# A change to a kernel

A Trainium2 kernel in raw Bass. Each change is traced through the code before it is run; then its result is given, and at the end why.

## The inputs

From the reference program:

~~~python
D_MODEL = 1024
BATCH = 1
SEQ = 1024
DEPTH = 1
GLA_HEADS = 4
GLA_DK = 64
GLA_DV = 128
GLA_KEY_W = GLA_HEADS * GLA_DK
GLA_VAL_W = GLA_HEADS * GLA_DV
GLA_GATE_RANK = 16
GLA_GATE_NORMALIZER = 16.0
GLA_CHUNK = 64
POOL_GROUPS = 4
POOL_WINDOWS = (2, 4, 8, 16)
POOL_W = D_MODEL // 2
POOL_GW = POOL_W // POOL_GROUPS
IN_WIDTHS = (GLA_KEY_W, GLA_KEY_W, GLA_VAL_W, GLA_VAL_W, GLA_GATE_RANK, POOL_W, D_MODEL, D_MODEL)
D_IN = sum(IN_WIDTHS)
N_GROUPS = 4
EXPERTS_PER_GROUP = 8
N_EXPERTS = N_GROUPS * EXPERTS_PER_GROUP
TOP_K_IN_GROUP = 2
D_EXPERT = 256
MOE_BLOCK = 128
NORM_EPS = 1e-6
MIX_WIDTH = D_MODEL
CONV_WIDTH = MIX_WIDTH // 2
ATTN_HEADS = 8
HEAD_DIM = (MIX_WIDTH - CONV_WIDTH) // ATTN_HEADS
ATTN_WIDTH = ATTN_HEADS * HEAD_DIM
CONV_K = 3
DILATED_CONFIGS = ((128, 1), (512, 4), (2048, 16))
Q_BLOCK = 128
NUM_BUCKETS = 32
MAX_DISTANCE = 1024
EPS = 1e-6
NEG = -1e30
_drawn_inputs = setup_inputs
def setup_inputs(seed=0):
    out = dict(first_inputs(seed))
    for name, value in second_inputs(seed + 1).items():
        if name != "x":
            out[name + "_2"] = value
    return out
def setup_inputs(seed=0):
    import zlib
    import numpy as np
    out = dict(_drawn_inputs(seed))
    spreads = {}
    factors = {'b_router_group': 7.763,
     'b_router_expert': 3.416,
     'conv_b_2': 8.0,
     'q_norm_w_2': 8.0,
     'k_norm_w_2': 8.0,
     'rel_bias_2': 3.091}
    for name, (base, spread) in spreads.items():
        noise = np.random.default_rng([zlib.crc32(name.encode()), seed]).standard_normal(out[name].shape)
        drawn = base * np.exp(spread * noise) if base else spread * noise
        out[name] = __import__('jax').numpy.asarray(drawn.astype(out[name].dtype))
    for name, factor in factors.items():
        out[name] = (out[name] * factor).astype(out[name].dtype)
    return out
~~~

## The kernel

This version passes the check below. Parts that the changes do not touch are left out, as marked.

~~~python
import numpy as np
import concourse.bass as bass
from concourse import mybir
F32 = mybir.dt.float32
F32R = mybir.dt.float32r
BF16 = mybir.dt.bfloat16
I32 = mybir.dt.int32
U32 = mybir.dt.uint32
ALU = mybir.AluOpType
ACTF = mybir.ActivationFunctionType
AX_X = mybir.AxisListType.X
P = 128
T = 1024
D = 1024
NT = T // P
# ... lines 16 to 24 left out
NU = 64
TERMS = ((0, 0), (0, 1), (1, 0))
def constants():
    p = np.arange(P)
    c = {}
    c["ident"] = np.eye(P, dtype=np.float32)
    same = (p[:, None] // 64) == (p[None, :] // 64)
    c["cumtri"] = (same & (p[:, None] <= p[None, :])).astype(np.float32)
    c["blk"] = (same / 64.0).astype(np.float32)
    c["upper"] = (p[:, None] < p[None, :]).astype(np.float32)
    c["ones"] = np.ones((P, P), np.float32)
    inv = np.zeros((4, 16), np.float32)
    for g in range(4):
        inv[g] = 1.0 / np.minimum(np.arange(16) + 1.0, float(2 << g))
    c["inv"] = np.broadcast_to(inv.reshape(1, 64), (P, 64))
    c["iota"] = np.broadcast_to(np.arange(P, dtype=np.float32), (P, P))
    c["base"] = np.broadcast_to(np.arange(32, dtype=np.float32) * 128.0, (P, 32))
    n = np.arange(16)
    c["tok"] = (1.0 + p[:, None] + 128.0 * (n // 2)[None, :] + 1024.0 * (n % 2)[None, :]).astype(np.float32)
    order = ["ident", "cumtri", "blk", "upper", "ones", "inv", "iota", "base", "tok"]
    at, n = {}, 0
    for k in order:
        at[k] = (n, c[k].shape[1])
        n += c[k].shape[1]
    table = np.concatenate([np.ascontiguousarray(c[k], dtype=np.float32) for k in order], axis=1)
    mask = (same & (p[:, None] <= p[None, :])).astype(np.int32)
    def bucket(rel):
        n = np.abs(rel)
        nf = np.maximum(n, 1).astype(np.float32)
        large = 8 + (np.log(nf / np.float32(8)) / np.float32(np.log(1024 / 8)) * np.float32(8)).astype(np.int32)
        return np.where(rel > 0, 16, 0) + np.where(n < 8, n, np.minimum(large, 15))
    da = np.arange(NGA) - 191
    m = np.arange(NGB) - 255
    mult = np.concatenate([(np.abs(da) <= 64).astype(int), (np.abs(m) <= 64).astype(int) + (m % 4 == 0)])
    off = np.concatenate([da, 4 * m])
    onehot = (bucket(off)[None, :] == np.arange(32)[:, None]).astype(np.float32)
    extra = np.where(mult == 0, NEG, np.log(np.maximum(mult, 1))).astype(np.float32)
    back = np.concatenate([np.arange(NGA)[::-1], NGA + np.arange(NGB)[::-1]])
    onehot, extra = onehot[:, back].copy(), extra[back]
    extra = np.broadcast_to(extra, (8, NGA + NGB)).copy()
    return at, table, mask, onehot, extra
def fa(ap, dims):
    return bass.AP(ap.tensor, ap.offset, [list(ap.ap[0])] + [list(d) for d in dims])
def flat(ap):
    return ap.rearrange("p b n -> p (b n)")
class Mute:
    def call(self, *a, **kw):
        return self
    matmul = transpose = activation = tensor_tensor = tensor_scalar = scalar_tensor_tensor = tensor_copy = call
    memset = reciprocal = copy_predicated = max = max_index = tensor_reduce = tensor_tensor_reduce = call
    dma_start = indirect_dma_start = then_inc = wait_ge = call
class Count:
    def __init__(self, nc, name, step):
        self.sem = nc.alloc_semaphore(name)
        self.step, self.n, self.value = step, 0, {}
class Tile:
    def __init__(self, k, name, pieces, slot, raw, hi, lo, after):
        tag = "_".join(str(x) for x in name)
        self.name, self.pieces, self.sem, self.after = name, pieces, f"w{slot}", after
        self.landed = (self.sem, (name, len(pieces) - 1))
        self.kk = max(p[1] for p in pieces)
        self.cc = max(p[3] for p in pieces)
        self.raw, self.hi, self.lo = raw, hi, lo
class Kernel:
    def __init__(self, nc, a, out, at):
        self.nc, self.a, self.out, self.ct = nc, a, out, at
        self.base = (nc.sbuf_base + 31) // 32 * 32
        self.count = {}
        self.dry = True
        self.ps = nc.alloc_psum_tensor("ps", [P, 8, 512], F32)
# ... lines 95 to 101 stand in the diff
        block_one(self)
        experts(self)
        block_two(self)
    def sb(self, name, shape, dt, off):
        return self.nc.alloc_sbuf_tensor_at(name, shape, dt, offset=self.base + off)
    def dram(self, name, shape, dt=F32):
        return self.nc.dram_tensor(name, shape, dt).ap()
    def cs(self, name):
        n, m = self.ct[name]
        return self.cst[:, n:n + m]
    def hit(self, name, key=None, step=1):
        if name not in self.count:
            self.count[name] = Count(self.nc, name, step)
        c = self.count[name]
        c.n += step
        if self.dry:
            c.value[key] = c.n
        assert key is None or c.value[key] == c.n, (name, key)
        return c.sem, step
    def dma(self, name, key=None):
        return self.hit(name, key, 16)
    def at(self, name, key=None):
        if self.dry:
            return None, 0
        return self.count[name].sem, self.count[name].value[key]
    def newest(self, name):
        return self.count[name].sem, self.count[name].n
    def counted(self):
        self.dry = False
        for c in self.count.values():
            c.n = 0
    def bank(self, key, n=0):
        if key not in self.banks:
            while self.nbank % 8 + n > 8 or any(self.nbank % 8 + j in self.kept for j in range(n)):
                self.nbank += 1
            self.put(key, self.nbank % 8, n)
            self.nbank += n
        return self.banks[key]
    def put(self, key, b, n):
        if key not in self.banks:
            self.banks[key] = b
            self.had[key] = list(dict.fromkeys(x for x in self.holder[b:b + n] if x is not None))
            self.holder[b:b + n] = [key] * n
        return self.banks[key]
    def emptied(self, key):
        if self.dry:
            return []
        return [self.at(*self.empties[x]) if x in self.empties else
                self.at("act_emptied" if x in self.count["act_emptied"].value else "dve_emptied", x) for x in self.had[key]]
    def add_tile(self, name, pieces, slot, raw, hi, lo, after=None):
        self.tile[name] = Tile(self, name, pieces, slot, raw, hi, lo, after)
def col_tile(w, c0, width=256):
    src = w[:, c0:c0 + width].rearrange("(k p) n -> p k n", p=P)
    return [(0, src.shape[1], 0, width, src)]
def part_bufs(k, name, raw, hi, lo):
    return ([k.sb(f"{name}_raw{i}", [P, 8, 256], F32, o) for i, o in enumerate(raw)],
            [k.sb(f"{name}_hi{i}", [P, 8, 256], F32R, o) for i, o in enumerate(hi)],
            [k.sb(f"{name}_lo{i}", [P, 8, 256], F32R, o) for i, o in enumerate(lo)])
def part_views(k, name, places):
    first = min(places)
    t = k.sb(name, [P, (max(places) - first) // 4 + 2048], F32R, first)
    return [fa(t[:, (x - first) // 4:(x - first) // 4 + 1], [(256, 8), (1, 256)]) for x in places]
def both(a, b, c):
    return bass.AP(a.tensor, a.offset + 256 * c, [list(a.ap[0]), [b.offset - a.offset, 2], [1, 256]])
def constants_and_vectors(k):
    sb = k.sb
    ncst = k.a["c_table"].shape[1]
    k.cst = sb("cst", [P, ncst], F32, 0)
    o = 4 * ncst
    k.cmask = sb("cmask", [P, P], I32, o)
    k.upb = sb("upb", [P, P], BF16, o + 512)
    k.oneb = sb("oneb", [P, P], BF16, o + 768)
# ... lines 174 to 192 left out
def block_one(k):
# ... lines 194 to 245 left out
    after = [("full", ends[19])] + [("full", ends[20])] * 3
# ... lines 247 to 254 left out
    k.rank = sb("rank", [P, NT, 2], F32, pers + 576)
# ... lines 256 to 266 left out
    k.brb = sb("brb", [P, 36], F32, pers + 1280)
# ... lines 268 to 277 left out
    k.L = rt("L", [P, NT, 32])
# ... lines 279 to 287 left out
    k.Mb = rt("Mb", [P, NT, 32], BF16)
    k.Cb = rt("Cb", [P, NT + 1, 32], BF16)
# ... lines 290 to 468 left out
def tensor_idle(k, pe, name, count, bank=None):
    key = ("idle", name)
    bk = k.bank(key, 1) if bank is None else k.put(key, bank, 1)
    k.empties[key] = ("idled", name)
    for t in k.emptied(key):
        pe.wait_ge(*t)
    for _ in range(count):
        ins = pe.matmul(k.ps[:, bk, 0:P], k.ident, k.ident, start=True, stop=True)
    ins.then_inc(*k.hit("idled", name))
# ... lines 478 to 615 left out
def tensor_gla(k, pe):
    def rows(c, i):
        key = ("r", c, i)
        if i == 0:
            pe.wait_ge(*k.at("w_lo", ("A", 15 + c)))
        k.put(key, (2 * i + c) % 3 if i < 2 else c, 1)
        for t in k.emptied(key):
            pe.wait_ge(*t)
        product_tokens(k, pe, key, ("A", 15 + c), lambda x, d: k.H1[x][:, d, i * P:(i + 1) * P]).then_inc(*k.hit("full", key))
# ... lines 625 to 631 left out
    rows(0, 0)
    tensor_scores(k, pe, 0)
    for i in range(NT):
        if i == 0 or i == NT - 2:
            rows(0, i + 1)
        if i < 2 or i == NT - 1:
            rows(1, i)
# ... lines 639 to 650 left out
def tensor_pool(k, pe, g):
    key = ("pm", g)
    bk = k.put(key, (0, 2, 4, 0)[g], 2)
    for t in k.emptied(key):
        pe.wait_ge(*t)
    pe.wait_ge(*k.at("gate_vector", ("pooled", g)))
    for half in range(2):
        ins = pe.matmul(k.ps[:, bk + half, :], k.poolw[:, g, :], k.uT[g][:, 16 + half * 512:528 + half * 512], start=True, stop=True)
    ins.then_inc(*k.hit("full", key))
def tensor_scores(k, pe, i):
    key = ("st", i)
    sb_ = k.put(key, 3, 2)
    for t in k.emptied(key):
        pe.wait_ge(*t)
    for h in range(4):
        hp, hl = h // 2, h % 2
        ins = pe.matmul(k.ps[:, sb_ + hl, hp * P:(hp + 1) * P], k.kT[hl * 64:hl * 64 + 64, hp, i * P:(i + 1) * P],
                        k.qT[hl * 64:hl * 64 + 64, hp, i * P:(i + 1) * P], start=True, stop=True)
    ins.then_inc(*k.hit("full", key))
def tensor_gla_out(k, pe, i):
    key = ("o", i)
    ob = k.put(key, 5, 2)
    for t in k.emptied(key):
        pe.wait_ge(*t)
    pe.wait_ge(*k.at("dve_emptied", ("st", i)))
    pe.wait_ge(*k.at("state_made", ("state", 2 * i + 1)))
    for h in range(4):
        hp, p0 = h // 2, (h % 2) * 64
        bk, col = ob + h % 2, (h // 2) * P
        pe.matmul(k.ps[:, bk, col:col + P], k.STm[i % 2][:, h, :], k.vt[:, i, h * P:(h + 1) * P], start=True, stop=False,
                  skip_group_check=True)
        for cc in range(2):
            c = 2 * i + cc
            if c == 0:
                continue
            ins = pe.matmul(k.ps[cc * 64:cc * 64 + 64, bk, col:col + P], k.qT[p0:p0 + 64, hp, c * 64:c * 64 + 64],
                            k.Sx[p0:p0 + 64, hp, c, :], start=False, stop=(cc == 1), skip_group_check=True)
    ins.then_inc(*k.hit("full", key))
def tensor_gla_turn(k, pe, i):
    key = ("ot", i)
    tb = k.put(key, 7, 1)
    for t in k.emptied(key):
        pe.wait_ge(*t)
    pe.wait_ge(*k.at("dve_emptied", ("o", i)))
    for h in range(4):
        ins = pe.transpose(k.ps[:, tb, h * P:(h + 1) * P], k.osc[i % 2][:, h * P:(h + 1) * P], k.ident)
    ins.then_inc(*k.hit("full", key))
def last_half(name, h):
    return (name, 7) if h else (name, 7, "first")
def tensor_branches(k, pe):
    k.nbank = 2
    for tt in range(4):
        name = ("A", 17 + tt)
        pe.wait_ge(*k.at("w_lo", name))
        for mm in range(2):
            m = 2 * tt + mm
            for t in k.bank(("bg", m), 2) * 0 or k.emptied(("bg", m)):
                pe.wait_ge(*t)
            for h in range(2):
                if m == 0:
                    pe.wait_ge(*k.at("dve_emptied", ("ot", 4 * h + 3)))
                ins = product_channels(k, pe, ("bg", m), name, mm * P, (k.ohi, k.olo), 4, parts=((512 * h, 512),))
            ins.then_inc(*k.hit("full", ("bg", m)))
            if m == 0:
                pe.wait_ge(*k.at("dve_emptied", ("pm", 3)))
            for t in k.bank(("bp", m), 2) * 0 or k.emptied(("bp", m)):
                pe.wait_ge(*t)
            if m < 7:
                product_channels(k, pe, ("bp", m), name, mm * P, (k.mhi, k.mlo), 4, k0=4).then_inc(*k.hit("full", ("bp", m)))
            else:
# ... lines 721 to 726 stand in the diff
        for n in ((1, 2) if tt == 2 else (tt,)):
            pe.wait_ge(*k.at("w_lo", ("O", n)))
        for t in k.bank(key, 1) * 0 or k.emptied(key):
            pe.wait_ge(*t)
        def lhs(x, c):
            if tt == 0 and x == 0 and (i == 0 or (i == 4 and c == 7)):
                pe.wait_ge(*k.at("lo_made", last_half("merged_lo", i // 4) if c == 7 else ("merged_lo", c)))
            return (k.ghi, k.glo)[x][:, c, i * P:(i + 1) * P]
        if tt == 2:
            ins = product_pair(k, pe, key, (("O", 1), ("O", 2)), lhs)
        else:
            ins = product_tokens(k, pe, key, ("O", tt), lhs)
        ins.then_inc(*k.hit("full", key))
    keep = [k.bank((x,), 1) for x in ("lg", "rk", "rows")]
    for x in ("lg", "rk", "rows"):
        for t in k.emptied((x,)):
            pe.wait_ge(*t)
    lb, rb, tb = keep
    k.kept = set(keep)
# ... lines 746 to 754 stand in the diff
            ins = pe.matmul(k.ps[:, tb, 0:NE], k.rowhot[:, i % 2, j, :], k.rowval[:, i % 2, j, :],
                            start=(i == 0 and j == 0), stop=(i == NT - 1 and j == 1))
        ins.then_inc(*k.hit("rows_added", i))
    for i in range(NT):
        out_proj(i, 0)
    for i in range(NT + 1):
        if i < NT:
            out_proj(i, 2)
        if 2 <= i < NT:
            rank(i - 2)
        if i > 0:
            key = ("h2", i - 1)
            bk = k.bank(key, 2)
            for t in k.emptied(key):
                pe.wait_ge(*t)
            for c in range(KC):
                if i == NT and c == 0:
                    pe.wait_ge(*k.at("scaled", "h2_half"))
                elif c == (4 if i == NT else 0):
                    pe.wait_ge(*k.at("scaled", ("h2_scaled", i - 1)))
                ins = pe.transpose(k.ps[:, bk + c // 4, (c % 4) * P:(c % 4 + 1) * P], k.h2[(i - 1) % 2][:, c * P:(c + 1) * P], k.ident)
                if i == NT and c == 3:
                    ins.then_inc(*k.hit("full", "h2_half"))
# ... lines 778 to 800 stand in the diff
    k.kept = set()
def tensor_turn_rows(k, pe, s, bk=0):
    v = k.xg[s][:].rearrange("p (d c) -> p c d", c=KC)
    for c in range(KC):
        ins = pe.transpose(k.ps[:, bk + c // 4, (c % 4) * P:(c % 4 + 1) * P], v[:, c, :], k.ident)
    return ins
def tensor_up(k, pe, q, s, parts):
    for c in range(KC):
        for j, (x, w) in enumerate(TERMS):
            ins = pe.matmul(k.ps[:, 2 + q, s * 256:s * 256 + 256], k.xT[q][x][:, c, :], parts[w][:, c, :],
                            start=(c == 0 and j == 0), stop=(c == KC - 1 and j == 2))
    return ins
def ya_out(e):
    return f"ya{e % 3}_out"
def tensor_turn_act(k, pe, q):
    v = k.sgm[q][:].rearrange("p (f j) -> p j f", j=2)
    for j in range(2):
        ins = pe.transpose(k.ps[:, 4, j * P:(j + 1) * P], v[:, j, :], k.ident)
    return ins
def tensor_down(k, pe, q, parts):
    wv = [x[:].rearrange("p (j h q) n -> p j h (q n)", j=2, h=2) for x in parts]
    for half in range(2):
        for f in range(2):
            for j, (x, w) in enumerate(TERMS):
                ins = pe.matmul(k.ps[:, 5 + half, :], k.aT[q][x][:, f, :], wv[w][:, f, half, :],
                                start=(f == 0 and j == 0), stop=(f == 1 and j == 2))
    return ins
def tensor_experts(k, pe):
    def turn(e):
        pe.wait_ge(*k.at(f"xg{e % 3}_in", e))
        if e > 0:
            pe.wait_ge(*k.at("xT_lo", e - 1))
        tensor_turn_rows(k, pe, e % 3).then_inc(*k.hit("xg_turned", e))
    def first_gate():
        t = k.tile["g", 0]
        pe.wait_ge(*k.at("xT_hi", 0))
        pe.wait_ge(*k.at("w_lo", t.name))
        for j, (x, w) in enumerate(TERMS):
            if j == 2:
                pe.wait_ge(*k.at("xT_lo", 0))
            for c in range(KC):
                ins = pe.matmul(k.ps[:, 2, 0:256], k.xT[0][x][:, c, :], (t.hi, t.lo)[w][:, c, :], start=(j == 0 and c == 0), stop=(j == 2 and c == KC - 1))
        return ins
    def up(e):
        q = e % 2
        if e > 0:
            pe.wait_ge(*k.at("xT_lo", e))
        if e >= 2:
            pe.wait_ge(*k.at("gated", e - 2))
        for s, kind in enumerate("gu"):
            t = k.tile[kind, e]
            pe.wait_ge(*k.at("w_lo", t.name))
            ins = first_gate() if t.name == ("g", 0) else tensor_up(k, pe, q, s, (t.hi, t.lo))
            ins.then_inc(*k.hit("e_used", t.name))
            if s == 0 and e < NE - 1:
                turn(e + 1)
    def turn_act(e):
        pe.wait_ge(*k.at("gated", e))
        if e > 0:
            pe.wait_ge(*k.at("aT_lo", e - 1))
        tensor_turn_act(k, pe, e % 2).then_inc(*k.hit("act_turned", e))
    def down(e):
        t = k.tile["d", e]
        pe.wait_ge(*k.at("aT_lo", e))
        if e > 0:
            pe.wait_ge(*k.at("ya_first", e - 1))
            pe.wait_ge(*k.at("ya_second", e - 1))
        pe.wait_ge(*k.at("w_lo", t.name))
        tensor_down(k, pe, e % 2, (t.hi, t.lo)).then_inc(*k.hit("e_used", t.name))
    pe.wait_ge(*k.at("dve_emptied", ("rows",)))
    pe.wait_ge(*k.at("rows_vector", "overflow_known"))
    tensor_idle(k, pe, "gather", 36, 7)
    turn(0)
    tensor_idle(k, pe, "rows", 5, 7)
# ... lines 875 to 993 left out
def tensor_head_scores(k, pe, u):
# ... lines 995 to 1002 left out
    for p0, s, qv in sides:
        pe.matmul(k.ps[:, s, 0:256], qv, k.kx[ch][p0:p0 + 64, blk * P:blk * P + 256], start=True, stop=True, tile_position=(p0, 0), skip_group_check=True)
    if blk == 0:
        pe.wait_ge(*k.at(*k.keys_sorted[ch]))
    for r in range(4):
        for side, (p0, s, qv) in enumerate(sides):
            ins = pe.matmul(k.ps[32 * r:32 * r + 32, s, 256:512], qv[:, 32 * r:32 * r + 32], k.kr[ch][p0:p0 + 64, r, :],
                            start=True, stop=True, tile_position=(p0, 32 * r), skip_group_check=True)
# ... lines 1011 to 1017 left out
def tensor_attention(k, pe):
    ps = k.ps
# ... lines 1020 to 1027 left out
    def out(u):
# ... lines 1029 to 1038 left out
        for c in range(2):
            vv = k.va[:, blk + c, h * 64:h * 64 + 64] if blk + c < 8 else k.va8[:, h * 64:h * 64 + 64]
            pe.matmul(o_, k.PT[sl][:, c * P:(c + 1) * P], vv, start=(c == 0), stop=False, skip_group_check=True)
        for c in range(2):
            for r in range(4):
                ins = pe.matmul(ps[32 * r:32 * r + 32, ob, h * 64:h * 64 + 64],
                                k.PT[sl][:, (2 + c) * P + 32 * r:(2 + c) * P + 32 * r + 32], k.vc[:, 2 * r + c, h * 64:h * 64 + 64],
                                start=False, stop=(c == 1), tile_position=(0, 32 * r), skip_group_check=True)
# ... lines 1047 to 1203 left out
def scalar_gla(k, act):
    def rows(c, i):
        key = ("r", c, i)
        act.wait_ge(*k.at("full", key))
        if i >= 4:
            act.wait_ge(*k.at("dve_emptied", ("o", i - 4)))
        elif i >= 2:
            act.wait_ge(*k.at("sg0_out", 14))
        dst, src = (k.rg[i % 4][:], k.ps[:, k.bank(key), :]) if 2 <= i < NT - 1 else (k.rg[i % 4][:, 256 - c * 256:512 - c * 256], k.ps[:, k.bank(key), 0:256])
        act.activation(dst, src, ACTF.Silu).then_inc(*k.hit("act_emptied", key))
    rows(0, 0)
    for i in range(NT):
        if i == 0 or i == NT - 2:
            rows(0, i + 1)
        if i < 2 or i == NT - 1:
            rows(1, i)
        if 1 <= i < NT - 2:
            rows(1, i + 1)
# ... lines 1222 to 1301 left out
def scalar_experts(k, act):
# ... lines 1303 to 1328 left out
    act.wait_ge(*k.at("route_vector", ("routed", NT - 1)))
# ... lines 1330 to 1501 left out
def rstd(k, dve, s, scale, key):
    dve.tensor_scalar(s, s, scale, EPS, ALU.mult, ALU.add).then_inc(*k.hit("vector_step"))
    dve.wait_ge(*k.newest("vector_step"))
    dve.reciprocal(s, s).then_inc(*k.hit("inverted", key))
def vector_norm1(k, dve):
# ... lines 1507 to 1534 left out
    dve.tensor_copy(k.upb[:], k.cs("upper")).then_inc(*k.hit("vector_made", ("rank_tables", 0)))
    dve.tensor_copy(k.oneb[:], k.cs("ones")).then_inc(*k.hit("vector_made", ("rank_tables", 1)))
# ... lines 1537 to 1541 left out
def vector_pool_sums(k, dve, g):
    def V(ins):
        ins.then_inc(*k.hit("vector_step"))
        dve.wait_ge(*k.newest("vector_step"))
# ... lines 1546 to 1674 left out
    m = fa(k.cmask[:], [(0, 2), (1, P)])
    for hl in range(2):
        ins = dve.copy_predicated(k.STm[i % 2][:].rearrange("p (a l) t -> p l a t", l=2)[:, hl], m,
                                  k.ps[:, sb_ + hl, 0:256].rearrange("p (h t) -> p h t", h=2))
    ins.then_inc(*k.hit("dve_emptied", ("st", i)))
def vector_gla_out(k, dve, i):
    dve.wait_ge(*k.at("squared", ("o_squared", (i, 3))))
    rstd(k, dve, k.stat[:, 16 + 4 * i:20 + 4 * i], 1.0 / P, ("o_inverse", i))
    dve.wait_ge(*k.at("rooted", ("o_root", i)))
    dve.wait_ge(*k.at("r_gained", i))
    ob = k.bank(("o", i))
    for h in range(4):
        ins = dve.scalar_tensor_tensor(k.osc[i % 2][:, h * P:(h + 1) * P], k.ps[:, ob + h % 2, (h // 2) * P:(h // 2 + 1) * P],
                                       k.stat[:, 16 + 4 * i + h:17 + 4 * i + h], k.rg[i % 4][:, h * P:(h + 1) * P], ALU.mult, ALU.mult)
    ins.then_inc(*k.hit("dve_emptied", ("o", i)))
def vector_split_o(k, dve, i):
    dve.wait_ge(*k.at("hi_made", ("o_hi", i)))
    src = k.ps[:, k.bank(("ot", i)), :].rearrange("p (h t) -> p h t", h=4)
    dve.tensor_tensor(k.olo[:, :, i * P:(i + 1) * P], src, k.ohi[:, :, i * P:(i + 1) * P], ALU.subtract).then_inc(*k.hit("dve_emptied", ("ot", i)))
def vector_branches(k, dve):
    for tt in range(4):
        rest_tile(k, dve, ("A", 18 + tt) if tt < 3 else ("O", 0))
        for mm in range(2):
            m = 2 * tt + mm
            s1, s2 = k.sg[0][m % 2], k.sg[1][m % 2]
            dve.wait_ge(*k.at("full", ("bg", m)))
            dve.wait_ge(*k.at(f"sgl0{m % 2}_in", m))
            by = k.bank(("bg", m))
            dve.tensor_tensor(s1[:], s1[:], flat(k.ps[:, by:by + 2, :]), ALU.mult).then_inc(*k.hit("dve_emptied", ("bg", m)))
            if m == 7:
                vector_last_merge(k, dve, s1, s2)
                continue
            dve.wait_ge(*k.at("full", ("bp", m)))
            dve.wait_ge(*k.at(f"sgl1{m % 2}_in", m))
            bp = k.bank(("bp", m))
            dve.tensor_tensor(s2[:], s2[:], flat(k.ps[:, bp:bp + 2, :]), ALU.mult).then_inc(*k.hit("dve_emptied", ("bp", m)))
            dve.wait_ge(*k.at("dve_emptied", ("bp", m)))
            dve.tensor_tensor(s1[:], s1[:], s2[:], ALU.add).then_inc(*k.hit("merged", ("merged", m)))
            dve.wait_ge(*k.at("hi_made", ("merged_hi", m)))
            dve.tensor_tensor(k.glo[:, m, :], s1[:], k.ghi[:, m, :], ALU.subtract).then_inc(*k.hit("lo_made", ("merged_lo", m)))
def vector_last_merge(k, dve, s1, s2):
    def low(h):
        t = slice(512 * h, 512 * h + 512)
        dve.wait_ge(*k.at("hi_made", last_half("merged_hi", h)))
        dve.tensor_tensor(k.glo[:, 7, t], s1[:, t], k.ghi[:, 7, t], ALU.subtract).then_inc(*k.hit("lo_made", last_half("merged_lo", h)))
    dve.wait_ge(*k.at("sgl11_in", 7))
    bp = k.bank(("bp", 7))
    for h in range(2):
        t = slice(512 * h, 512 * h + 512)
        dve.wait_ge(*k.at("full", last_half("bp", h)))
        dve.tensor_tensor(s2[:, t], s2[:, t], k.ps[:, bp + h, :], ALU.mult).then_inc(*k.hit("dve_emptied", last_half("bp", h)))
        dve.wait_ge(*k.at("dve_emptied", last_half("bp", h)))
        dve.tensor_tensor(s1[:, t], s1[:, t], s2[:, t], ALU.add).then_inc(*k.hit("merged", last_half("merged", h)))
        low(h)
def vector_out(k, dve):
    def take(i, tt):
        key = ("op", i, tt)
        dve.wait_ge(*k.at("full", key))
        if tt == 0:
            dve.wait_ge(*k.at(f"x{i}", "res"))
        c0, n = (256, 512) if tt == 2 else (256 * tt, 256)
        dst = k.x1[:, i, c0:c0 + n]
        dve.tensor_tensor(dst, dst, k.ps[:, k.bank(key), 0:n], ALU.add).then_inc(*k.hit("dve_emptied", key))
    for i in range(NT):
        take(i, 0)
        if i % 2 and i < 6:
            rest_tile(k, dve, ("O", 1 + i // 2))
    dve.memset(k.G8[:], -3.0e38).then_inc(*k.hit("vector_step"))
    dve.memset(k.Cb[:, 0, :], 0.0).then_inc(*k.hit("vector_step"))
    dve.wait_ge(*k.newest("vector_step"))
# ... lines 1745 to 1751 stand in the diff
        if i < NT:
            take(i, 3)
            dve.wait_ge(*k.at("squared", ("h2_squared", i)))
            if i == NT - 1:
                s = k.stat[:, 48 + i:49 + i]
                dve.wait_ge(*k.at("squared", "h2_part"))
                dve.tensor_scalar(s, s, k.stat[:, 49 + i:50 + i], EPS, ALU.add, ALU.add).then_inc(*k.hit("vector_step"))
                dve.wait_ge(*k.newest("vector_step"))
                dve.reciprocal(s, s).then_inc(*k.hit("inverted", ("h2_inverse", i)))
            else:
                rstd(k, dve, k.stat[:, 48 + i:49 + i], 1.0 / D, ("h2_inverse", i))
            dve.wait_ge(*k.at("rooted", ("h2_root", i)))
            if i == 0:
                dve.wait_ge(*k.at("router_in", 2))
            for c0, c1, key in (((0, 512, "h2_half"), (512, D, ("h2_scaled", i))) if i == NT - 1 else ((0, D, ("h2_scaled", i)),)):
                dve.scalar_tensor_tensor(k.h2[i % 2][:, c0:c1], k.x1[:, i, c0:c1], k.stat[:, 48 + i:49 + i], k.g2b[:, c0:c1], ALU.mult,
# ... lines 1768 to 1773 stand in the diff
        ins.then_inc(*k.hit("vector_step"))
        dve.wait_ge(*k.newest("vector_step"))
    L, G8, M8, X8, ohg, es = k.L, k.G8, k.M8, k.X8, k.ohg, k.es
# ... lines 1777 to 1783 stand in the diff
    V(dve.tensor_tensor(ohg[:, i, :], k.cs("iota")[:, 0:4], fa(X8[:, i, 0:1], [(0, 4)]), ALU.is_equal))
    V(dve.tensor_tensor(k.eg[:], L[:, i, :].rearrange("p (g e) -> p g e", g=4), fa(ohg[:, i, :], [(1, 4), (0, 8)]), ALU.mult))
    V(dve.tensor_reduce(es[:, i, :], k.eg[:].rearrange("p g e -> p e g"), AX_X, ALU.add))
    V(dve.max(k.m8[:, i, :], es[:, i, :]))
    dve.tensor_tensor(k.w12[:, 1, i:i + 1], k.m8[:, i, 1:2], k.m8[:, i, 0:1], ALU.subtract).then_inc(*k.hit("vector_step"))
    V(dve.max_index(k.x8[:, i, :], k.m8[:, i, :], es[:, i, :]))
    V(dve.scalar_tensor_tensor(k.exp[:, i, :], fa(X8[:, i, 0:1], [(0, 2)]), 8.0, k.x8[:, i, 0:2], ALU.mult, ALU.add))
    V(dve.tensor_tensor(k.O[:, i, :, :], fa(k.cs("iota")[:, 0:1], [(0, 2), (1, 32)]), fa(k.exp[:, i, 0:1], [(1, 2), (0, 32)]), ALU.is_equal))
    dve.tensor_tensor(k.Mb[:, i, :], k.O[:, i, 0, :], k.O[:, i, 1, :], ALU.add).then_inc(*k.hit("route_vector", ("routed", i)))
    dve.wait_ge(*k.at("route_vector", ("routed", i)))
    if i >= 2:
        dve.wait_ge(*k.at("rows_added", i - 2))
    dve.tensor_tensor(k.rowval[:, i % 2, :, :], k.O[:, i, :, :], fa(k.cs("tok")[:, 2 * i:2 * i + 1], [(1, 2), (0, 32)]),
                      ALU.mult).then_inc(*k.hit("vector_step"))
    dve.tensor_tensor(k.Cb[:, i + 1, :], k.Cb[:, i, :], k.Mb[:, i, :], ALU.add).then_inc(
        *(k.hit("rows_vector", "counted") if i == NT - 1 else k.hit("route_vector", ("added", i))))
    if i < NT - 1:
        dve.wait_ge(*k.at("route_vector", ("added", i)))
def vector_rank(k, dve, i):
# ... lines 1803 to 1809 stand in the diff
    if i >= 2:
        dve.wait_ge(*k.at("rows_added", i - 2))
    dve.tensor_scalar(k.rowhot[:, i % 2, 0, :], k.cs("iota"), k.rank[:, i, 0:1], None, ALU.is_equal).then_inc(*k.hit("vector_step"))
    dve.tensor_scalar(k.rowhot[:, i % 2, 1, :], k.cs("iota"), k.rank[:, i, 1:2], None, ALU.is_equal).then_inc(*k.hit("rows_vector", ("row_onehot", i)))
def vector_rows(k, dve):
    def put(ins):
        ins.then_inc(*k.hit("vector_step"))
        return k.newest("vector_step")
    v = k.ps[:, k.bank(("rows",)), 0:NE]
    dve.wait_ge(*k.at("rows_added", NT - 1))
    put(dve.tensor_scalar(k.rv[:], v, float(T - 1), None, ALU.add))
    put(dve.tensor_scalar(k.none_i[:], v, 0.0, float(NOROW), ALU.is_equal, ALU.mult))
    dve.wait_ge(*put(dve.tensor_scalar(k.none_f[:], v, 0.0, float(NOROW), ALU.is_equal, ALU.mult)))
    dve.wait_ge(*put(dve.tensor_scalar(k.rtok[:], k.rv[:], T - 1, None, ALU.bitwise_and)))
    dve.tensor_copy(k.row3[:, 0:3], k.rtok[:, 0:3]).then_inc(*k.hit("rows_vector", "first_rows"))
    dve.tensor_tensor(k.rowi[:, 0:NE], k.rtok[:], k.none_i[:], ALU.add).then_inc(*k.hit("rows_vector", "gather_rows"))
    dve.scalar_tensor_tensor(k.rowy[:, 0:NE], v, -1.0, k.none_f[:], ALU.add, ALU.add).then_inc(*k.hit("dve_emptied", ("rows",)))
    tot = k.ps[:, k.bank(("rk",)), 256:288]
    dve.wait_ge(*k.at("ranked", "totals"))
    dve.wait_ge(*put(dve.tensor_tensor(k.ovn[:], fa(tot[0:1, :], [(1, 32), (0, 8)]),
                                       fa(k.cst[0:1, k.ct["base"][0] + 1:k.ct["base"][0] + 9], [(0, 32), (1, 8)]), ALU.is_gt)))
    dve.wait_ge(*put(dve.tensor_reduce(k.bf[:, 0:1], flat(k.ovn[:]), AX_X, ALU.add)))
    dve.tensor_copy(k.ovi[:, 16:17], k.bf[:, 0:1]).then_inc(*k.hit("rows_vector", "count_known"))
    dve.tensor_copy(k.total[:], tot).then_inc(*k.hit("rows_vector", "overflow_known"))
def vector_overflow_rows(k, dve):
    def put(ins):
        ins.then_inc(*k.hit("o_step"))
        return k.newest("o_step")
    def V(ins):
        dve.wait_ge(*put(ins))
    sc, ct = k.sc, k.ct
    put(dve.memset(sc[0][:], 0.0))
    put(dve.memset(sc[1][:], 0.0))
    V(dve.tensor_tensor(k.ovk[:], fa(k.total[:], [(1, 32), (0, 8)]),
                        fa(k.cst[:, ct["base"][0] + 1:ct["base"][0] + 9], [(0, 32), (1, 8)]), ALU.is_gt))
    V(dve.tensor_reduce(k.obs[:], k.ovk[:], AX_X, ALU.add))
    V(dve.tensor_copy(sc[0][:, 32:64], k.obs[:]))
    cur = 0
    for s in range(5):
        V(dve.tensor_tensor(sc[1 - cur][:, 32:64], sc[cur][:, 32:64], sc[cur][:, 32 - (1 << s):64 - (1 << s)], ALU.add))
        cur = 1 - cur
    incl = sc[cur]
    V(dve.tensor_tensor(k.obs[:], incl[:, 32:64], k.obs[:], ALU.subtract))
    V(dve.tensor_scalar(k.obs[:], k.obs[:], P * 1.0, -1.0 * P, ALU.mult, ALU.add))
    rank, exp = (x[:].rearrange("p i j -> p (i j)") for x in (k.rank, k.exp))
    V(dve.tensor_tensor(k.tmp[:], fa(k.cs("iota")[:, 0:1], [(0, 16), (1, 32)]), fa(exp[:, 0:1], [(1, 16), (0, 32)]), ALU.is_equal))
    V(dve.tensor_tensor(k.tmp[:], k.tmp[:], fa(k.obs[:, 0:1], [(0, 16), (1, 32)]), ALU.mult))
    V(dve.tensor_reduce(k.ofs[:], k.tmp[:], AX_X, ALU.add))
    V(dve.tensor_tensor(k.ofs[:], k.ofs[:], rank, ALU.add))
    V(dve.tensor_scalar(k.ofs[:], k.ofs[:], -1.0 * P * NOV, None, ALU.add))
    V(dve.scalar_tensor_tensor(k.ofs[:], rank, 1.0 * P, k.ofs[:], ALU.is_ge, ALU.mult))
    V(dve.tensor_scalar(k.ofs[:], k.ofs[:], 1.0 * P * NOV, None, ALU.add))
    V(dve.tensor_copy(k.bk_i[:, 0, :], k.ofs[:]))
    V(dve.tensor_scalar(k.bk_i[:, 1, :], k.bk_i[:, 0, :], 127, None, ALU.bitwise_and))
    V(dve.tensor_scalar(k.bk_i[:, 0, :], k.bk_i[:, 0, :], 7, None, ALU.arith_shift_right))
    V(dve.tensor_copy(k.bk_f[:], k.bk_i[:]))
    for n in range(16):
        put(dve.tensor_scalar(k.inrow[:, n, :], k.cs("iota"), k.bk_f[:, 1, n:n + 1], None, ALU.is_equal))
        V(dve.tensor_scalar(k.inblk[:, n, :], k.cs("iota")[:, 0:NOV], k.bk_f[:, 0, n:n + 1], k.cs("tok")[:, n:n + 1],
                            ALU.is_equal, ALU.mult))
    i1 = incl[0:1, 32:64]
    n0 = ct["iota"][0]
    V(dve.tensor_tensor(k.be[:], fa(i1, [(0, 16), (1, 32)]), fa(k.cst[0:1, n0:n0 + 16], [(1, 16), (0, 32)]), ALU.is_le))
    V(dve.tensor_reduce(k.bf[:, 0:16], k.be[:], AX_X, ALU.add))
    V(dve.tensor_scalar(k.bf[:, 0:16], k.bf[:, 0:16], float(NE - 1), None, ALU.min))
    dve.tensor_copy(k.ovi[:, 0:16], k.bf[:, 0:16]).then_inc(*k.hit("o_tables", "slots_known"))
    v = k.ps[:, 0, 0:NOV]
    dve.wait_ge(*k.at("o_tensor", "o_rows"))
    put(dve.tensor_scalar(k.rv[:, 0:NOV], v, float(T - 1), None, ALU.add))
    put(dve.tensor_scalar(k.none_i[:, 0:NOV], v, 0.0, float(NOROW), ALU.is_equal, ALU.mult))
# ... lines 1880 to 1883 left out
def vector_experts(k, dve):
    def V(ins):
        ins.then_inc(*k.hit("vector_step"))
        dve.wait_ge(*k.newest("vector_step"))
# ... lines 1888 to 1965 left out
def vector_last_norm(k, dve):
    def V(ins):
        ins.then_inc(*k.hit("vector_step"))
        dve.wait_ge(*k.newest("vector_step"))
# ... lines 1970 to 1989 left out
        s1, s2, both = k.stat[:, 64 + 2 * i:65 + 2 * i], k.stat[:, 65 + 2 * i:66 + 2 * i], k.stat[:, 64 + 2 * i:66 + 2 * i]
# ... lines 1991 to 2014 left out
def vector_project2(k, dve):
    def V(ins):
        ins.then_inc(*k.hit("vector_step"))
        dve.wait_ge(*k.newest("vector_step"))
# ... lines 2019 to 2088 left out
def vector_attention(k, dve):
    def V(ins):
        ins.then_inc(*k.hit("vector_step"))
        dve.wait_ge(*k.newest("vector_step"))
    ps, tb = k.ps, k.tb
# ... lines 2094 to 2177 left out
def gpsimd_gather(k, pool, s, rows):
    return pool.indirect_dma_start(k.xg[s][:], None, k.h2d, bass.IndirectOffsetOnAxis(rows, 0), bounds_check=T - 1, oob_is_err=False)
# ... lines 2180 to 2182 left out
def gpsimd_experts(k, pool):
# ... lines 2184 to 2194 left out
    pool.wait_ge(*k.at("rows_vector", "first_rows"))
    for e in range(3):
        gpsimd_gather(k, pool, e, k.row3[:, e:e + 1]).then_inc(*k.dma(f"xg{e}_in", e))
    pool.wait_ge(*k.at("rows_vector", "gather_rows"))
    pool.wait_ge(*k.at("dve_emptied", ("rows",)))
    pool.wait_ge(*k.at("rows_vector", "overflow_known"))
# ... lines 2201 to 2244 left out
def sync_first(k, sp):
    a = k.a
    def rows(i):
        sp.dma_start(k.xt[i][:], a["x"][i * P:(i + 1) * P, :]).then_inc(*k.dma(f"x{i}", "in"))
    rows(0)
    rows(1)
    load_tile(k, sp, ("A", 0))
    rows(2)
    load_tile(k, sp, ("A", 1))
    for i in range(3, NT):
        rows(i)
# ... lines 2256 to 2275 left out
def sync_branches(k, sp):
# ... lines 2277 to 2309 left out
    sp.dma_start(k.brb[:], k.a["b_router"].partition_broadcast(P)).then_inc(*k.dma("router_in", 1))
# ... lines 2311 to 2487 left out
def build(nc, a, out, at):
# ... lines 2489 to 2513 left out
    for e in (pe, act, dve, pool, sp):
        e.wait_ge(*k.at("rows_vector", "overflow_known"))
# ... lines 2516 to 2537 left out
    at, table, mask, onehot, extra = constants()
# ... lines 2539 to 2559 left out
    at, arr = arrays_of({k: np.asarray(v) for k, v in inputs.items()})
# ... lines 2561 to 2564 left out
~~~

## The check

Each version is built for the chip and then run in the instruction-level simulator with its race detector on. The run must end, and the outputs must be finite and agree with the reference within bounds. A version can fail by a data race, a semaphore race, a deadlock, NaN or inf, wrong values, a read of memory that it has not written, or a refusal by the build. The simulator fills memory that was never written with NaN and refuses most reads of bytes that still belong to an earlier tile.

## Change 1, to the kernel above

~~~diff
--- before.py
+++ after.py
@@ -95,7 +95,7 @@
         self.banks, self.had, self.holder = {}, {}, [None] * 8
         self.nbank, self.kept = 0, set()
         self.empties = {("inc", c): ("state_made", ("state", min(4 * c + 4, 15))) for c in range(4)}
-        self.empties["lg",] = ("route_vector", ("routed", NT - 1))
+        self.empties["lg",] = ("rows_vector", ("row_onehot", NT - 1))
         self.empties["rk",] = ("rows_vector", "overflow_known")
         self.tile = {}
         constants_and_vectors(self)
@@ -721,6 +721,8 @@
                 for h in range(2):
                     product_channels(k, pe, ("bp", m), name, mm * P, (k.mhi, k.mlo), 4, k0=4,
                                      parts=((512 * h, 512),)).then_inc(*k.hit("full", last_half("bp", h)))
+def rank_place(k, i):
+    return k.ps[:, k.bank(("lg",)), 0:32] if i == NT - 1 else k.ps[:, k.bank(("rk",)), 32 * i:32 * i + 32]
 def tensor_out(k, pe):
     def out_proj(i, tt):
         key = ("op", i, tt)
@@ -746,9 +748,9 @@
     lg = k.ps[:, lb, :].rearrange("p (i n) -> p i n", i=NT)
     def rank(i):
         pe.wait_ge(*k.at("route_vector", ("routed", i)))
-        pe.matmul(k.ps[:, rb, 32 * i:32 * i + 32], k.upb[:], k.Mb[:, i, :], start=True, stop=False, skip_group_check=True)
-        pe.matmul(k.ps[:, rb, 32 * i:32 * i + 32], k.oneb[:], k.Cb[:, i, :], start=False, stop=True,
-                  skip_group_check=True).then_inc(*k.hit("ranked", i))
+        out = rank_place(k, i)
+        pe.matmul(out, k.upb[:], k.Mb[:, i, :], start=True, stop=False, skip_group_check=True)
+        pe.matmul(out, k.oneb[:], k.Cb[:, i, :], start=False, stop=True, skip_group_check=True).then_inc(*k.hit("ranked", i))
     def rows(i):
         pe.wait_ge(*k.at("rows_vector", ("row_onehot", i)))
         for j in range(2):
@@ -778,23 +780,23 @@
             ins.then_inc(*k.hit("full", key))
         if i < NT:
             out_proj(i, 3)
-        else:
-            rank(i - 2)
         if 2 <= i < NT:
             rows(i - 2)
         if i > 0:
             pe.wait_ge(*k.at("router_in", 2))
             for c in range(KC):
                 if i == NT and c == 0:
+                    pe.wait_ge(*k.at("logits_read", NT - 2))
                     pe.wait_ge(*k.at("act_emptied", "h2_half"))
                 elif c == (4 if i == NT else 0):
                     pe.wait_ge(*k.at("act_emptied", ("h2", i - 1)))
                 ins = pe.matmul(lg[:, i - 1, 0:36], k.h2T[(i - 1) % 2][:, c, :], k.wr[:, c, :], start=(c == 0), stop=(c == KC - 1))
             ins.then_inc(*k.hit("logits", i - 1))
-    rows(NT - 2)
-    tensor_idle(k, pe, "route", 10)
+    rank(NT - 2)
+    tensor_idle(k, pe, "route", 14)
     rank(NT - 1)
     tensor_idle(k, pe, "rank", 5)
+    rows(NT - 2)
     rows(NT - 1)
     pe.wait_ge(*k.at("rows_vector", "counted"))
     pe.matmul(k.ps[:, rb, 256:288], k.oneb[:], k.Cb[:, NT, :], start=True, stop=True, skip_group_check=True).then_inc(*k.hit("ranked", "totals"))
@@ -1745,7 +1747,7 @@
     for i in range(NT + 1):
         if i < NT:
             take(i, 2)
-        if i >= 2:
+        if 2 <= i < NT:
             vector_rank(k, dve, i - 2)
         if i == 4:
             rest_tile(k, dve, k.worder[0])
@@ -1768,6 +1770,7 @@
                                          ALU.mult).then_inc(*k.hit("scaled", key))
         if i > 0:
             vector_route(k, dve, i - 1)
+    vector_rank(k, dve, NT - 2)
     vector_rank(k, dve, NT - 1)
 def vector_route(k, dve, i):
     def V(ins):
@@ -1777,7 +1780,9 @@
     lg = k.ps[:, k.bank(("lg",)), :].rearrange("p (i n) -> p i n", i=NT)
     dve.wait_ge(*k.at("logits", i))
     dve.tensor_tensor(G8[:, i, 0:4], lg[:, i, 0:4], k.brb[:, 0:4], ALU.add).then_inc(*k.hit("vector_step"))
-    V(dve.tensor_tensor(L[:, i, :], lg[:, i, 4:36], k.brb[:, 4:36], ALU.add))
+    dve.tensor_tensor(L[:, i, :], lg[:, i, 4:36], k.brb[:, 4:36], ALU.add).then_inc(*k.hit("logits_read", i))
+    dve.wait_ge(*k.newest("vector_step"))
+    dve.wait_ge(*k.at("logits_read", i))
     V(dve.max(M8[:, i, :], G8[:, i, :]))
     dve.tensor_tensor(k.gx[:, i, :], G8[:, i, 0:4], fa(M8[:, i, 0:1], [(0, 4)]), ALU.subtract).then_inc(*k.hit("vector_step"))
     V(dve.max_index(X8[:, i, :], M8[:, i, :], G8[:, i, :]))
@@ -1803,7 +1808,7 @@
     def V(ins):
         ins.then_inc(*k.hit("vector_step"))
         dve.wait_ge(*k.newest("vector_step"))
-    rk = k.ps[:, k.bank(("rk",)), 32 * i:32 * i + 32]
+    rk = rank_place(k, i)
     dve.wait_ge(*k.at("ranked", i))
     V(dve.tensor_tensor(k.tr[:], k.O[:, i, :, :], fa(rk, [(0, 2), (1, 32)]), ALU.mult))
     V(dve.tensor_reduce(k.rank[:, i, :], k.tr[:], AX_X, ALU.add))
~~~

### Trace

1. The diff in order.
 - `empties["lg",]` moves from `("routed", NT - 1)` to `("row_onehot", NT - 1)` on `rows_vector`.
 - `rank_place` is new: tile 7 goes to columns 0:32 of the `lg` bank, tiles 0 to 6 stay in `rk`.
 - Tensor `rank` writes through it.
 - Trip i = 8 on the tensor side loses `rank(6)` and gains a wait on `logits_read` 6.
 - The tail becomes rank(6), idle 14, rank(7), idle 5, rows(6), rows(7), totals.
 - The vector side runs `vector_rank(6)` after `vector_route(7)`.
 - In `vector_route`, the L add increments the new semaphore `logits_read`, and two waits follow.
 - `vector_rank` reads through `rank_place`.

2. `empties["lg",]`: is the new release late enough? The last use of the bank is now `dve.tensor_tensor(k.tr[:], k.O[:, i, :, :], fa(rk, ...))` for i = 7. `V` waits for it, then the reduce, then the two `is_equal`, the second of which carries `("row_onehot", 7)`. That increment follows the read. The key exists in `rows_vector`, so `at` finds it. The experts, which use fixed banks, first wait for `"overflow_known"`, the last increment of `vector_rows`. The old `routed` 7 would have been too early; the new one is not.

3. `rank_place`, shapes and columns. `lg` is 512 columns cut into 8 of 64; tile 0 holds logits in 0:36, tile 7 in 448:484. Rank 7 therefore overwrites columns 0:32, the logits of tile 0, which `vector_route(0)` copied into G8 and L long before. The slice is `[128, 32]`, as in `rk`, so `fa(rk, [(0, 2), (1, 32)])` fits both. O is in SBUF, so the multiply has a single PSUM input, which the Trainium skill's PSUM page allows. Both callers get the bank by `k.bank(("lg",))`, allocated in `keep`, as `rk` is.

4. Written bits in the `lg` bank. Per the Trainium skill's PSUM page, a first matmul clears the bits of the whole 2 KiB bank on the quadrants it writes, and leaves data alone. Rank 7 starts with `start=True` after the matmuls of logits 7, which closed at c = 7; matmuls run in program order. No group is open in the bank. The `k.oneb` matmul with `start=False` then adds onto columns the first one has just set. The sum is right.

5. Does rank(7) write the `lg` bank while the vector engine reads it? `pe.wait_ge(*k.at("route_vector", ("routed", 7)))` precedes it. In `vector_route(7)` the G8 and L adds are the only readers of `lg`, and both are waited for before `routed` 7. After that nothing on the vector side touches the bank until `vector_rank(7)`, which waits on `ranked` 7. No collision.

6. The removed block: `rank(6)` at i = 8 also brought the wait on `routed` 6. What leaned on it? Logits 7 are written in trip 8 into the bank from which route(6) reads logits 6. For middle trips, e.g. i = 5, `rank(3)` waits `routed` 3, so logits 4 follow the read of logits 3. For i = 8 the new `pe.wait_ge(*k.at("logits_read", NT - 2))` stands at c = 0, before the first matmul. The G8 add carries only `vector_step`; is its read over when the L add completes? The Trainium skill gives VectorE a strict FIFO queue, and the next vector instruction starts only after the flush when nothing lets it begin earlier. The hold rules allow close starts, though the reads are earlier in the same engine; the L add streams 32 elements after G8's 4, through the same pipe, and finishes later. `vector_gla_out` signals four PSUM reads by its last one in the same form. The order holds. The rest of trip 8 (the `h2` banks, `h2T`, `h2`) has its own waits: `emptied`, `scaled`, `act_emptied`.

7. Who orders the `rk` bank now? Passing order: rank(i) follows rows(i-1), which waits `row_onehot` i-1, after the read of rank i-1. For rank(6): rows(5) is in trip 7 and waits `row_onehot` 5, so the read of rank 5 is over. Rank(7) has no rows(6) ahead of it any more, so `vector_rank(6)` may read `rk` while it runs; but rank 7 is in `lg`, another bank. The totals matmul into `rk` 256:288 comes after rows(6) and rows(7), hence after `row_onehot` 6 and 7. Closed. Columns 224:256 of `rk` are now unwritten; the printed readers take 32*i for i up to 6 and 256:288 only.

8. Deadlock, by hand. Vector trip 7: rank(5) needs `ranked` 5 (tensor trip 7, before h2 6). route(6) needs `logits` 6 (end of tensor trip 7) and `rows_added` 4 (trip 6). Tensor trip 7 has rows(5), needing `row_onehot` 5 from vector_rank(5), which precedes route(6). Tensor trip 8 waits `h2_half`, then `logits_read` 6, both from vector trip 7, which need nothing of tensor trip 8. Vector trip 8: route(7) needs `logits` 7 and `rows_added` 5 (tensor trip 7). Tail: rank(6) needs `routed` 6; rank(7) needs `routed` 7; vector_rank(6) needs `ranked` 6 and `rows_added` 4; vector_rank(7) needs `ranked` 7 and `rows_added` 5; rows(6) and rows(7) need their one-hots. Every wait points backwards. The idle matmuls take banks in the same allocation order as before, with `route` then `rank`.

9. Double slots. `rowhot` and `rowval` go by i % 2. Tile 6 uses slot 0, tile 7 slot 1. route(7) writes `rowval` slot 1 after `rows_added` 5. vector_rank(7) writes `rowhot` slot 1 likewise. rows(6) now comes later, but nothing writes slot 0 again. `k.tr` is reused by rank 7 after V has waited for the reduce of rank 6. `Cb[:, 7]` was written by route(6), whose `added` wait precedes `routed` 7; `Cb[:, 8]` is read by totals after `counted`.

10. `rows_vector` values. `"counted"` now comes before `row_onehot` 6 and 7. All are increments of one engine in one order, and the dry pass records the same order that the second pass asserts. The wait for `row_onehot` 6 thus also covers `counted`, harmlessly. `rowval` of tile 7 is incremented on `vector_step` and covered by the `newest` wait inside vector_rank(6). No wait can be met by a foreign increment.

11. The new semaphore: `logits_read` steps by 1 per tile, 1 to 8, from the vector engine alone; the tensor wait is for 7. `newest("vector_step")` before it still covers the G8 write that `dve.max` reads, and the `logits_read` i wait covers L. The Trainium skill counts 256 semaphores per core; the number in use stands in left-out lines, so the total cannot be formed, and one more is small growth. In the dry pass `at` returns `(None, 0)`, accepted by `Mute`.

12. Weighing. The riskiest new access is rank 7 in the logits bank, read by `vector_rank(7)`. It is closed before by `routed` 7 and afterwards by `empties["lg",]` set to `row_onehot` 7; the logits collision in trip 8 is closed by `logits_read` 6. What remains is the unseen semaphore total and the left-out users of these banks. The forecast is a pass.

Verdict before the run: it passes the check (chance of passing: 88 in 100).

### Result

The version passed the check. It also gave the right result on a Trainium2 chip.

## Why change 1 passed

A near version failed with a data race:

~~~text
PsumBankConflict: PSUM bank conflict (core 0): PE WRITE(ps) and the earlier DVE READ(ps) both use PSUM bank 2, partitions 0-31, and nothing orders them: the earlier instruction is DVE instruction #445 and engine PE is only synchronized with DVE instructions through #443.
Prior Instruction I-8563 : DVE TensorTensor out=[dt.float32@L_143_set+192:[[256, 128], [1, 32]]] in=[dt.float32@ps_set+1412:[[4096, 128], [1, 32]], dt.float32@brb_142_set+4:[[36, 128], [1, 32]]] op=AluOpType.add  update:S[vector_step]++1
[cut]
~~~

From that version to this one (the hunks that bear on the fault; 4 others are left out):

~~~diff
--- before.py
+++ after.py
@@ -785,4 +787,5 @@
             for c in range(KC):
                 if i == NT and c == 0:
+                    pe.wait_ge(*k.at("logits_read", NT - 2))
                     pe.wait_ge(*k.at("act_emptied", "h2_half"))
                 elif c == (4 if i == NT else 0):
@@ -1778,5 +1781,7 @@
     dve.wait_ge(*k.at("logits", i))
     dve.tensor_tensor(G8[:, i, 0:4], lg[:, i, 0:4], k.brb[:, 0:4], ALU.add).then_inc(*k.hit("vector_step"))
-    V(dve.tensor_tensor(L[:, i, :], lg[:, i, 4:36], k.brb[:, 4:36], ALU.add))
+    dve.tensor_tensor(L[:, i, :], lg[:, i, 4:36], k.brb[:, 4:36], ALU.add).then_inc(*k.hit("logits_read", i))
+    dve.wait_ge(*k.newest("vector_step"))
+    dve.wait_ge(*k.at("logits_read", i))
     V(dve.max(M8[:, i, :], G8[:, i, :]))
     dve.tensor_tensor(k.gx[:, i, :], G8[:, i, 0:4], fa(M8[:, i, 0:1], [(0, 4)]), ALU.subtract).then_inc(*k.hit("vector_step"))
~~~

The place most easily broken is the logits bank in tensor trip 8. In the kernel before the change, `rank(i - 2)` ran there before the logits matmuls, and its wait on `("routed", 6)` also guaranteed that `vector_route(6)` had read its logits. The change moves that call to the tail, so the guarantee goes with it.

The near version's run shows the gap. The earlier access reads `ps_set+1412`: bank 2 starts at element 1024, and 388 = 6·64 + 4, so it is `lg[:, 6, 4:36]`. It writes `L` at +192 = 6·32. This is tile 6's L add, and the engine PE was ordered only through #443, while the read is #445. The PE write is not named; it is likely the first matmul of logits 7.

The lines that differ close it: the L add now carries `k.hit("logits_read", i)`, and `pe.wait_ge(*k.at("logits_read", NT - 2))` stands before that matmul.

The rule is from the message and the Trainium skill's PSUM page: two engines must not use one bank and quadrant unordered, even at different columns. Rank 7's new place in that bank is held by `("routed", 7)` before it.

The trace in hindsight. Step 6 decided it: it asked what leaned on the removed `rank(6)`, found that `routed` 6 had protected the read of logits 6, and closed it with `logits_read` 6. The near version's message is about that same read. Steps 3, 5 and 7 recount correctly: tile 7 of `lg` starts at 448, rank 7 takes columns 0:32, and 224:256 of `rk` stay unwritten. Step 11 left the semaphore total open because its lines are left out; the pass settles that for the build, as it does step 12's doubt over unseen users of the two banks.

To carry over. When a change moves a matmul call to a later place, list the waits inside it and ask which later writes to the same PSUM bank relied on them; each must still be ordered after the reader's instruction, as the wait on `logits_read` does here.
